# A change to a kernel

A Trainium2 kernel in raw Bass. Each change is traced through the code before it is run; then its result is given, and at the end why.

## The inputs

From the reference program:

~~~python
D_MODEL = 1024
BATCH = 1
SEQ = 256
DEPTH = 2
HEAD_DIM = 64
BLOCK = 128
A_Q_HEADS = 8
A_KV_HEADS = 2
A_GROUP = A_Q_HEADS // A_KV_HEADS
A_WINDOW = 128
B_HEADS = 8
C_HEADS = 16
C_PATTERNS = ((128, 1), (512, 4), (2048, 16))
MEM_LEN = 256
X_HEADS = 4
X_HEAD_DIM = D_MODEL // X_HEADS
D_FF = 2816
RMS_EPS = 1e-6
A_Q_W = A_Q_HEADS * HEAD_DIM
A_KV_W = A_KV_HEADS * HEAD_DIM
B_W = B_HEADS * HEAD_DIM
EVEN_IN = A_Q_W + 2 * A_KV_W + 3 * B_W
EVEN_MIX = A_Q_W + B_W
ODD_IN = 3 * C_HEADS * HEAD_DIM
ODD_MIX = C_HEADS * HEAD_DIM
EPS = 1e-6
A_HEADS = 8
A_DHEAD = 64
A_QK = A_HEADS * 2 * A_DHEAD
A_V = A_HEADS * 2 * A_DHEAD
Q_BLOCK = 128
M_HEADS = 8
M_DQK = 64
M_DV = 128
M_QK = M_HEADS * M_DQK
M_V = M_HEADS * M_DV
CONV_K = 4
CHUNK = 64
F_BIAS_OFFSET = 3.0
FFN_SCALE = 0.5
SPLIT_SIZES = [A_QK, A_QK, A_V, M_QK, M_QK, M_V, M_V, M_HEADS, M_HEADS, 2 * D_MODEL]
SPLIT_IDX = [int(v) for v in np.cumsum(SPLIT_SIZES)[:-1]]
C_IN = int(sum(SPLIT_SIZES))
def setup_inputs(seed=0):
    out = dict(first_inputs(seed))
    for name, value in second_inputs(seed + 1).items():
        if name != "x":
            out[name + "_2"] = value
    return out
def setup_inputs(seed=0):
    import zlib
    import numpy as np
    out = dict(_drawn_inputs(seed))
    spreads = {}
    factors = {'ffn1_norm': 2.839,
     'ev_q_gain': 8.0,
     'ev_k_gain': 8.0,
     'od_q_gain': 8.0,
     'od_k_gain': 8.0,
     'xa_norm': 8.0,
     'xa_mem_norm': 7.409,
     'xa_q_gain': 8.0,
     'xa_k_gain': 8.0,
     'ffn2_norm': 3.619,
     'attn_lam_q1_2': 34.71,
     'conv_b_2': 32.739,
     'igate_b_2': 200.0,
     'gate_b_2': 64.0,
     'ffn2_norm_post_2': 19.989,
     'ev_sinks': 8.0,
     'ffn1_norm_pre_2': 8.0,
     'ffn1_norm_post_2': 8.0,
     'mix_norm_pre_2': 5.994,
     'attn_lam_q2_2': 7.668,
     'attn_lam_k2_2': 8.0,
     'attn_norm_w_2': 8.0,
     'fgate_b_2': 4.374,
     'mlstm_norm_w_2': 8.0,
     'mix_norm_post_2': 8.0,
     'ffn2_norm_pre_2': 5.098}
    for name, (base, spread) in spreads.items():
        noise = np.random.default_rng([zlib.crc32(name.encode()), seed]).standard_normal(out[name].shape)
        drawn = base * np.exp(spread * noise) if base else spread * noise
        out[name] = __import__('jax').numpy.asarray(drawn.astype(out[name].dtype))
    for name, factor in factors.items():
        out[name] = (out[name] * factor).astype(out[name].dtype)
    return out
~~~

## The kernel

This version passes the check below. Parts that the changes do not touch are left out, as marked.

~~~python
import math
from contextlib import ExitStack
import numpy as np
import concourse.bass as bass
from concourse import mybir
F32 = mybir.dt.float32
F32R = mybir.dt.float32r
ALU = mybir.AluOpType
ACT = mybir.ActivationFunctionType
AX = mybir.AxisListType
P = 128
D = 1024
T = 256
C = D // P
DFF = 2816
FJ = DFF // P
HD = 64
# ... lines 18 to 21 left out
RING = 6
# ... lines 23 to 86 left out
class Tally:
    def __init__(self):
        self.count = {}
    def next(self, sem, k=1):
        self.count[sem] = self.count.get(sem, 0) + k
        return self.count[sem]
    def so_far(self, sem):
        return self.count.get(sem, 0)
def build(nc, stream_d, x_d, mem_d, vec_d, con_d, biasa_d, biasc_d, heads_d, out_d, stages=STAGES):
    total = sum(TILES[s] for s, _ in stages)
    with ExitStack() as ctx:
        def sb(name, shape, dt=F32):
            return ctx.enter_context(nc.sbuf_tensor(name, shape, dt))
        def sem(name):
            return ctx.enter_context(nc.semaphore(name))
# ... lines 102 to 125 left out
        w_hi = sb("w_hi", [P, RING, D], F32R)
        w_lo = sb("w_lo", [P, RING, D], F32R)
# ... lines 128 to 134 left out
        mx = sb("mx", [P, 4, 2])
        nmx = sb("nmx", [P, 4, 2])
        rs = sb("rs", [P, 4, 2])
        es = sb("es", [P, 4, 2])
        rr = sb("rr", [P, 4, 2])
        lam = sb("lam", [P, 8])
        lamt = sb("lamt", [P, HD])
# ... lines 142 to 148 stand in the diff
        STAT = 6
        FFN_STAT = 3
        def has_post(stage, index):
            return stage == "mix" or stage == "ffn" and index >= 4
        def gate_up_of(j, after_mixer):
            return bank[4 + 2 * (j % 2)], bank[2 if j == 0 and after_mixer else 5 + 2 * (j % 2)]
        ones = con[:, CON["ones"]:CON["ones"] + P]
# ... lines 156 to 162 left out
        def gain(name, c=0):
            return vec[:, VEC[name] + c:VEC[name] + c + 1]
        def acc(c):
            return bank[c // 2][:, (c % 2) * T:(c % 2 + 1) * T]
        raw_loaded = [sem(f"raw_loaded{i}") for i in range(RAW)]
        hi_split, lo_split, tile_mm, acc_done = sem("hi_split"), sem("lo_split"), sem("tile_mm"), sem("acc_done")
        gate_read, up_read, first_scaled = sem("gate_read"), sem("up_read"), sem("first_scaled")
        silu_done, hmul_done, hhi_done, hlo_done = sem("silu_done"), sem("hmul_done"), sem("hhi_done"), sem("hlo_done")
        x_ready, sq_made, sq_first, sq_second = sem("x_ready"), sem("sq_made"), sem("sq_first"), sem("sq_second")
        ss_ready, root_ready, rstd_ready = sem("ss_ready"), sem("root_ready"), sem("rstd_ready")
        norm_hi, norm_lo, mem_hi, mem_lo = sem("norm_hi"), sem("norm_lo"), sem("mem_hi"), sem("mem_lo")
        rcol_mm, rcol_ready = sem("rcol_mm"), sem("rcol_ready")
        w_evac, v_ready = sem("w_evac"), sem("v_ready")
        hsq, hss, hroot, hrecip, h_bc, qk_ready = (sem("hsq"), sem("hss"), sem("hroot"), sem("hrecip"), sem("h_bc"),
                                                   sem("qk_ready"))
        wide_added = sem("wide_added")
        s_mm, max_done, exp_done, recip_done = sem("s_mm"), sem("max_done"), sem("exp_done"), sem("recip_done")
        p_ready, a_part, a_ready = sem("p_ready"), sem("a_part"), sem("a_ready")
        tr_done, pt_ready = sem("tr_done"), sem("pt_ready")
        o_done, o_hi, o_lo, o_out = sem("o_done"), sem("o_hi"), sem("o_lo"), sem("o_out")
        zb_mm, bounded, tb_ready, sp_ready = sem("zb_mm"), sem("bounded"), sem("tb_ready"), sem("sp_ready")
        af_mm, ex_ready = sem("af_mm"), sem("ex_ready")
        g_x, g_sp, g_rows, gcol_mm, gcol_ready = (sem("g_x"), sem("g_sp"), sem("g_rows"), sem("gcol_mm"),
                                                  sem("gcol_ready"))
        conv_ready, silu_qk = sem("conv_ready"), sem("silu_qk")
        mb_mm, st_mm, d_ready, wt_ready, eb_ready = (sem("mb_mm"), sem("st_mm"), sem("d_ready"), sem("wt_ready"),
                                                     sem("eb_ready"))
        pm_ready, nd_mm, hm_ready = sem("pm_ready"), sem("nd_mm"), sem("hm_ready")
# ... lines 191 to 196 stand in the diff
        x_loaded = [sem(f"x_loaded{half}") for half in range(2)]
        mem_loaded, bias_loaded = sem("mem_loaded"), sem("bias_loaded")
        act_step, dve_step, pool_step, out_done = sem("act_step"), sem("dve_step"), sem("pool_step"), sem("out_done")
        def groups_of(kind):
            if kind == "even":
                return [dict(maps=[([t], [4], slice(HD * m, HD * m + HD), t + 4 * m) for m in range(2)],
                             outs=[(m, HD * m, HD, HD * m, 0) for m in range(2)], dst=[t]) for t in range(4)]
            if kind == "odd":
                return [dict(maps=[([t], [8 + t], slice(HD * m, HD * m + HD), 2 * t + m) for m in range(2)],
                             outs=[(m, P * t + HD * m, HD, HD * m, 0) for m in range(2)], dst=[t]) for t in range(8)]
            if kind == "xa":
                return [dict(maps=[([8 + 2 * h, 9 + 2 * h], [2 * h, 2 * h + 1], slice(0, P), None)],
                             outs=[(0, T * h + P * m, P, 0, T * m) for m in range(2)], dst=[2 * h, 2 * h + 1])
                        for h in range(4)]
            return [dict(maps=[([h], [8 + h], slice(HD * m, HD * m + HD), None) for m in range(2)],
                         outs=[(0, P * h, P, 0, 0)], dst=[h]) for h in range(8)]
        T_BANK, O_BANK = 4, 6
# ... lines 214 to 225 left out
        def head_norm_of(name, i, layer):
            if name in ("evq", "odq"):
                return halves, False, [gain(name)] * 2, 1.0, 1
            if name in ("evk", "odk"):
                return halves, False, [gain(name)] * 2, 1.0 / HD, 0
            if name == "xaq":
                return ones, True, [gain(f"xaq{layer}", e) for e in range(2)], 1.0, 2
            if name == "xak":
                return ones, True, [gain(f"xak{layer}", e) for e in range(2)], 1.0 / T, 0
            if name == "diff":
                return ones[:, 0:32], False, [gain(f"diffw{layer}")] * 2, 1.0 / (P * diff_scale(layer) ** 2), 3 + layer
            return ones[:, 0:32], False, [gain(f"lstmw{layer}", 2 * i + e) for e in range(2)], 1.0 / P, 6
# ... lines 238 to 321 left out
                    5: [("gated", 2)], 6: [("gated", 3)]}.get(k, [])
        def hn_squares(name, g):
            if name in ("diff", "lstm"):
                return sq[:, 4 * (g % 2) + 2:4 * (g % 2) + 4, :]
            return (hmid, sil)[g % 2][:, :, :]
        blk = ctx.enter_context(nc.Block())
        @blk.sync
# ... lines 329 to 339 stand in the diff
                for k in range(RAW):
                    sp.wait_ge(lo_split, i * RAW + (k + 1))
                    load(i * RAW + (RAW + k), k)
# ... lines 343 to 349 stand in the diff
        @blk.tensor
        def _(pe):
            t = Tally()
            at = [0]
            turn = [0]
            last_read = [None, None]
            qk_of = {}
# ... lines 357 to 368 left out
            def mm(out, lhsT, rhs, start, stop, shared=False):
                return nc.tensor.matmul(out, lhsT, rhs, start=start, stop=stop, skip_group_check=shared)
            def wait_split(n):
                pe.wait_ge(hi_split, n + 1)
                pe.wait_ge(lo_split, n + 1)
            def w_tile(n, slot, out, hi, lo, ready=None, beside=0):
                wait_split(n)
                for c in range(C):
                    if ready:
                        ready(c)
                    wh, wl = w_hi[:, slot, c * P:(c + 1) * P], w_lo[:, slot, c * P:(c + 1) * P]
                    if beside and c == 0:
                        mm(out[:, 0:T + beside], wh, both_of[id(hi)][:, c, 0:T + beside], True, False)
                    else:
                        mm(out[:, 0:T], wh, hi[:, c, :], c == 0, False)
                    mm(out[:, 0:T], wh, lo[:, c, :], False, False)
                    last = mm(out[:, 0:T], wl, hi[:, c, :], False, c == C - 1)
                return last.then_inc(tile_mm, 1)
# ... lines 387 to 393 left out
            def first_chunk(outs, n, hi, lo, ready, shared):
                pe.wait_ge(norm_hi, first_high[0])
                parts = [(outs[i], w_hi[:, (n + i) % RING, 0:P], w_lo[:, (n + i) % RING, 0:P]) for i in range(3)]
                for out, wh, wl in parts:
                    mm(out[:, 0:T], wh, hi[:, 0, :], True, False, shared)
                    mm(out[:, 0:T], wl, hi[:, 0, :], False, False, shared)
                ready(0)
                for out, wh, wl in parts:
                    mm(out[:, 0:T], wh, lo[:, 0, :], False, False, shared)
            def three(buf, tiles, where):
                k, n = turn[0] % 2, at[0]
                outs = [bank[i] for i in where or (W_BANKS[k], W_BANKS[1 - k], T_BANK)]
                hi, lo = act_of[buf]
                ready = fresh.pop(buf)
# ... lines 408 to 415 left out
                for c in range(1 if rescaled[0] else 0, C):
                    ready(c)
                    for i in range(3):
                        slot = (n + i) % RING
                        wh, wl = w_hi[:, slot, c * P:(c + 1) * P], w_lo[:, slot, c * P:(c + 1) * P]
# ... lines 421 to 423 left out
                        if c == C - 1:
                            last.then_inc(tile_mm, 1)
# ... lines 426 to 434 left out
            def v_half(buf, half):
# ... lines 436 to 438 left out
                hi, lo = act_of[buf]
# ... lines 440 to 442 left out
                for e in range(4):
                    c = 4 * half + e
                    wh, wl = w_hi[:, slot, e * T:(e + 1) * T], w_lo[:, slot, e * T:(e + 1) * T]
# ... lines 446 to 450 left out
                last.then_inc(tile_mm, 1)
# ... lines 452 to 467 left out
            def keep_going(n):
                for _ in range(n):
                    mm(bank[T_BANK][:, 0:T], ones, con[:, 0:T], True, True)
# ... lines 471 to 497 left out
                return (lambda c: sum_squares(stat) if c == C // 2 else None) if rescaled[0] else None
            def once(s, value):
                return lambda c: pe.wait_ge(s, value) if c == 0 else None
            def ffn(k, after_mixer):
                base = k * FJ
                n0 = at[0]
# ... lines 504 to 509 stand in the diff
                        first_chunk(outs, n0, hi, lo, ready, True)
                    for c in range(1 if rescaled[0] else 0, C):
                        ready(c)
                        for i in range(3):
                            slot = (n0 + i) % RING
                            wh, wl = w_hi[:, slot, c * P:(c + 1) * P], w_lo[:, slot, c * P:(c + 1) * P]
                            mm(outs[i][:, 0:T], wh, hi[:, c, :], c == 0, False, True)
                            mm(outs[i][:, 0:T], wh, lo[:, c, :], False, False, True)
                            last = mm(outs[i][:, 0:T], wl, hi[:, c, :], False, c == C - 1, True)
                            if c == C - 1:
                                last.then_inc(tile_mm, 1)
                def gate_up(n, slot, j, J, beside=0):
                    for part, freed in ((0, gate_read), (1, up_read)):
                        pe.wait_ge(freed, J - 1)
                        w_tile(n + part, (slot + part) % RING, gate_up_of(j, False)[part], hi, lo, None, beside * (1 - part))
                def last_two(n, J):
# ... lines 526 to 528 left out
                    for c in range(C):
                        for e in range(2):
                            slot, jj = (n + e) % RING, 2 * e
                            wh, wl = w_hi[:, slot, c * P:(c + 1) * P], w_lo[:, slot, c * P:(c + 1) * P]
                            mm(acc(c), wh, h[0][:, jj, :], False, False, True)
                            mm(acc(c), wh, h[1][:, jj, :], False, False, True)
                            last = mm(acc(c), wl, h[0][:, jj, :], False, e == 1, True)
                            if c == C - 1:
                                last.then_inc(tile_mm, 1)
                        if c % 2 and c < C - 1:
                            last.then_inc(acc_done, 1)
                def down(n, slot, jj, J, first=False):
                    wait_split(n)
                    pe.wait_ge(hlo_done, J + 1)
                    for c in range(C):
                        out = acc(c)
                        wh, wl = w_hi[:, slot, c * P:(c + 1) * P], w_lo[:, slot, c * P:(c + 1) * P]
                        mm(out, wh, h[0][:, jj, :], first and c % 2 == 0, False, True)
                        mm(out, wh, h[1][:, jj, :], False, False, True)
                        last = mm(out, wl, h[0][:, jj, :], False, False, True)
                    last.then_inc(tile_mm, 1)
                (hi, lo), h = act_of["a"], act_of["b"]
                s0 = n0 % RING
# ... lines 552 to 554 left out
                w_tile(n0 + 3, (s0 + 3) % RING, gate_up_of(1, False)[1], hi, lo, sums_at_half(FFN_STAT), BESIDE)
                gate_up(n0 + 4, (s0 + 4) % RING, 2, base + 2, BESIDE)
                pe.wait_ge(root_ready, t.so_far(root_ready))
                down(n0 + 6, s0, 0, base, first=True)
                gate_up(n0 + 7, (s0 + 1) % RING, 3, base + 3, BESIDE)
                down(n0 + 9, (s0 + 3) % RING, 1, base + 1)
# ... lines 561 to 606 left out
            def head_sums(name, i, layer, a, b):
# ... lines 608 to 624 left out
                else:
                    tiles = range(1 if a == b else 2)
                    outs = [bank[STAT][64 * pair + 32 * e:64 * pair + 32 * e + 32, 0:T] for e in tiles]
# ... lines 628 to 639 left out
            def head_spread(name, layer, group):
# ... lines 641 to 644 left out
                outs = [bank[k] for k in spread_banks(name, group[-1][0]) if k is not None]
# ... lines 646 to 652 left out
                for p, (i, a, b) in enumerate(group):
# ... lines 654 to 656 left out
                    for e in range(1 if a == b else 2):
                        part = slice(64 * p + 32 * e, 64 * p + 32 * e + 32)
# ... lines 659 to 664 left out
            def attention(kind, layer):
# ... lines 666 to 689 left out
                def values(g):
# ... lines 691 to 701 left out
                    outs = groups[g]["outs"]
# ... lines 703 to 727 left out
                def outputs(tile, c0, c1):
                    hi, lo = act_of["a" if kind == "xa" else "b"]
# ... lines 730 to 807 left out
            def lstm(layer):
# ... lines 809 to 819 left out
                def rows(h):
# ... lines 821 to 828 left out
                    part = slice(HD * (h % 2), HD * (h % 2) + HD)
# ... lines 830 to 857 left out
            def tail_part(tile, hi, lo, c0, c1):
# ... lines 859 to 864 left out
                for c in range(c0, c1):
                    wh, wl = w_hi[:, slot, c * P:(c + 1) * P], w_lo[:, slot, c * P:(c + 1) * P]
                    mm(out[:, 0:T], wh, hi[:, c, :], c == 0, False)
                    mm(out[:, 0:T], wh, lo[:, c, :], False, False)
                    last = mm(out[:, 0:T], wl, hi[:, c, :], False, c == C - 1)
                if c1 == C:
                    last.then_inc(tile_mm, 1)
            def mixer(kind, layer):
# ... lines 873 to 884 left out
                for _ in att[0]:
# ... lines 886 to 895 left out
                if kind != "mix":
# ... lines 897 to 899 left out
                    for _ in range(C - 3):
                        w_next("b", x_ready)
# ... lines 902 to 908 left out
                    for u in projection_between(k, layer):
                        unit(*u)
                tail("a", pairs(t.next(sp_lo, 4) - 4), mrg_ready)
                merged = t.next(sp_lo, C) - C
                fresh["b"] = lambda c: pe.wait_ge(sp_lo, merged + c + 1)
                for k in range(C):
                    w_next("b", y_ready)
# ... lines 916 to 924 stand in the diff
                    ffn(index, previous != "ffn")
                else:
                    mixer(stage, index)
                previous = stage
                rescaled[0] = has_post(stage, index)
        @blk.scalar
        def _(act):
# ... lines 932 to 947 left out
            def split(m, raw_slot, slot, count_raw, used=True):
                act.wait_ge(raw_loaded[raw_slot], count_raw)
                if used:
                    act.wait_ge(tile_mm, m - (RING - 1))
                nc.scalar.copy(w_hi[:, slot, :], raw[:, raw_slot, :]).then_inc(hi_split, 1)
            def split_to(m):
                while done[0] < min(m, total):
                    n = done[0]
                    split(n, n % RAW, n % RING, 16 * (n // RAW + 1), n >= RING)
                    done[0] += 1
            def next_tile():
                split_to(at[0] + AHEAD + 1)
# ... lines 960 to 965 left out
            def high(hi, source, name, c, signal):
                nc.scalar.activation(hi[:, c, :], source, ACT.Copy, scale=gain(name, c)).then_inc(signal, 1)
# ... lines 968 to 972 left out
            def square(c, source):
                nc.scalar.activation(sq[:, c, :], source, ACT.Square).then_inc(sq_made, 1)
            def token_scale(factor, e, following):
                scale = rt[:, 0, 0:T]
                root(scale, factor, e)
                if following:
                    act.wait_ge(root_ready, t.so_far(root_ready))
                    nc.scalar.activation(rt[:, 1, 0:T], scale, ACT.Square, scale=math.sqrt(EPS * D / P))\
                        .then_inc(floor_made, 1)
            def pre_root(out, stat=STAT):
                root(out, 1.0 / D, 6 if rescaled[0] else 0, stat)
            def x_high(name, c):
                act.wait_ge(x_ready, t.next(x_ready))
                if name:
                    high(high_of["a"], x[:, c, :], name, c, norm_hi)
                    square(c, x[:, c, :])
            def ffn(k, following, after_mixer):
                base, n0 = k * FJ, at[0]
                def silu(jj, ready, count):
                    act.wait_ge(ready, count)
                    nc.scalar.activation(sil[:, jj, :], sil[:, jj, :], ACT.Silu).then_inc(silu_done, 1)
                def h_high(jj, J, to=None):
                    act.wait_ge(hmul_done, J + 1)
                    nc.scalar.copy(high_of["b"][:, to or jj, :], hmid[:, jj, :]).then_inc(hhi_done, 1)
                def step(u, n, J, splits, last=False):
# ... lines 998 to 1003 left out
                    if not last:
                        act.wait_ge(tile_mm, n + 3)
                    h_high(u, J, 2 if last else None)
                split_to(n0 + 6 if rescaled[0] else n0 + 5)
                pre_root(rstd["x"][:, :], FFN_STAT)
                warm(ACT.Silu)
                split_to(n0 + 7 if rescaled[0] else n0 + 6)
                silu(0, first_scaled, 3 * k + 1)
                split_to(n0 + 7)
                h_high(0, base)
                split_to(n0 + 8)
                silu(1, first_scaled, 3 * k + 3)
                h_high(1, base + 1)
                first = n0 + 4 + AHEAD
                rounds = (FJ - 2) // 4 - 1
                with act.Fori(0, rounds) as i:
                    for u in range(4):
# ... lines 1021 to 1023 left out
                        step(u % 2, i * 12 + (n0 + 4 + 3 * u), i * 4 + (base + 2 + u), splits)
                done[0] = first + 12 * rounds
                for j in range(2 + 4 * rounds, FJ):
                    split_to(n0 + 3 * j + 1 + AHEAD)
                    step(j % 2, n0 + 3 * j - 2, base + j, None, j == FJ - 1)
                at[0] += FFN_TILES
                split_to(at[0] + AHEAD)
                t.next(acc_done, 3)
                if following or k >= 4:
                    warm(ACT.Sqrt)
                if k >= 4:
                    for g in range(C // 2):
                        if g < 3:
                            act.wait_ge(acc_done, t.so_far(acc_done) - 2 + g)
                        else:
                            act.wait_ge(tile_mm, at[0])
                        for c in (2 * g, 2 * g + 1):
                            square(c, acc(c))
                    token_scale(4.0 / D, 5, following)
                for c in range(C):
                    x_high(following, c)
            def unit(kind, *u):
# ... lines 1046 to 1057 left out
                elif kind in ("v", "vh"):
                    _, norm, dst, i = u[:4]
# ... lines 1060 to 1064 left out
                    act.wait_ge(tile_mm, at[0])
# ... lines 1066 to 1085 left out
                elif kind == "hb":
                    name, _, group = u
# ... lines 1088 to 1096 left out
                elif kind == "gated":
                    i = u[0]
                    act.wait_ge(ym_ready, t.next(ym_ready))
                    act.wait_ge(tile_mm, gates_end[0])
# ... lines 1101 to 1118 left out
            def head_root(name, i, layer, a, b):
                _, wide, _, factor, e = head_norm_of(name, i, layer)
# ... lines 1121 to 1136 left out
            def attention(kind, layer):
# ... lines 1138 to 1144 left out
                def exps(g):
                    if g >= 2:
                        act.wait_ge(recip_done, base[recip_done] + g - 1)
                    for m, (_, _, _, head) in enumerate(groups[g]["maps"]):
                        k = 2 * (g % 2) + m
                        act.wait_ge(max_done, base[max_done] + nm * g + m + 1)
                        if kind == "even":
                            nc.scalar.activation(es[:, k, :], nmx[:, k, :], ACT.Exp,
                                                 bias=gain("sinks", head)).then_inc(act_step, 1)
                            t.next(act_step)
                        for b, (lo, hi) in enumerate(spans(kind)):
                            p = score[:, g % 2, m, lo:hi]
                            source, sign = (bank[2 * (g % 2)][:, lo:hi], 1.0) if kind == "xa" else (p, -1.0)
# ... lines 1158 to 1163 left out
                def turned(g, m):
# ... lines 1165 to 1168 left out
                    nc.scalar.copy(pt[:, ts % 2, 0:cols], bank[T_BANK][:, 0:cols]).then_inc(pt_ready, 1)
# ... lines 1170 to 1248 left out
            def merge_gates(layer, c0, c1):
                for c in range(c0, c1):
                    nc.scalar.activation(z[:, 32 + c, :], z[:, 32 + c, :], ACT.Sigmoid,
                                         bias=gain(f"gateb{layer}", c)).then_inc(gate_ready, 1)
            def mixer(kind, layer, following):
# ... lines 1254 to 1262 left out
                for _ in att[0]:
# ... lines 1264 to 1269 left out
                if kind != "mix":
                    for c in range(C):
# ... lines 1272 to 1274 left out
                        if c:
                            x_high(following, c - 1)
                    turn[0] += C if kind == "even" else C - 1
                    x_high(following, C - 1)
# ... lines 1279 to 1290 left out
                def part(k):
                    act.wait_ge(mrg_ready, t.next(mrg_ready))
                    nc.scalar.copy(high_of["b"][:, k, :], z[:, 16 + k, :]).then_inc(sp_hi, 1)
                for k in range(C):
                    next_tile()
                    if k:
                        part(k - 1)
                part(C - 1)
                for k in range(C):
                    next_tile()
                    out = bank[W_BANKS[(turn[0] + k) % 2]][:, 0:T]
                    act.wait_ge(tile_mm, at[0])
                    square(k, out)
                    nc.scalar.copy(z[:, 8 + k, :], out).then_inc(y_ready, 1)
# ... lines 1305 to 1316 stand in the diff
            act.wait_ge(par_loaded, 16)
            split_to(AHEAD)
            previous = "ffn"
            for (stage, index), following in zip(stages, gains_after(stages)):
                if stage == "ffn":
                    ffn(index, following, previous != "ffn")
                else:
                    mixer(stage, index, following)
# ... lines 1325 to 1327 left out
        def _(dve):
# ... lines 1329 to 1337 left out
            def chain(ins):
                ins.then_inc(dve_step, 1)
                dve.wait_ge(dve_step, t.next(dve_step))
            def minus(out, a, hi):
                return nc.vector.tensor_tensor(out, a, hi.bitcast(F32), ALU.subtract)
            def split(m, raw_slot, slot):
                dve.wait_ge(hi_split, m + 1)
                minus(w_lo[:, slot, :], raw[:, raw_slot, :], w_hi[:, slot, :]).then_inc(lo_split, 1)
            def split_to(m):
                while done[0] < min(m, total):
                    split(done[0], done[0] % RAW, done[0] % RING)
                    done[0] += 1
            def next_tile():
                split_to(at[0] + AHEAD + 1)
# ... lines 1352 to 1359 left out
            def low(hi, lo, source, name, c, made, signal):
                dve.wait_ge(made, t.next(made))
                nc.vector.scalar_tensor_tensor(lo[:, c, :], source, gain(name, c), hi[:, c, :].bitcast(F32),
                                               ALU.mult, ALU.subtract).then_inc(signal, 1)
            def add_squares():
                base = t.so_far(sq_made)
                t.next(sq_made, C)
                for c in range(C // 2 + 1, C):
                    dve.wait_ge(sq_made, base + c + 1)
                    chain(nc.vector.tensor_tensor(sq[:, C // 2, :], sq[:, C // 2, :], sq[:, c, :], ALU.add))
                dve.wait_ge(sq_first, t.next(sq_first))
                nc.vector.tensor_tensor(sq[:, C // 2, :], sq[:, C // 2, :], sq[:, 0, :], ALU.add).then_inc(sq_second, 1)
# ... lines 1372 to 1376 left out
            def fold_squares():
                dve.wait_ge(sq_made, t.next(sq_made, C))
                for n in (4, 2, 1):
                    chain(nc.vector.tensor_tensor(sq[:, 0:n, :], sq[:, 0:n, :], sq[:, n:2 * n, :], ALU.add))
                dve.wait_ge(floor_made, t.next(floor_made))
                nc.vector.tensor_tensor(sq[:, 0, :], sq[:, 0, :], rt[:, 1, 0:T], ALU.add).then_inc(sq_second, 1)
            def part_of_squares():
                base = t.so_far(sq_made)
                for c in range(1, C - 2):
                    dve.wait_ge(sq_made, base + c + 1)
                    ins = nc.vector.tensor_tensor(sq[:, 0, :], sq[:, 0, :], sq[:, c, :], ALU.add)
# ... lines 1388 to 1392 left out
            def restore_x():
                for c in range(C):
                    ins = nc.vector.tensor_tensor(x[:, c, :], x[:, c, :], rstd["m"][:, :], ALU.mult)
                    if c < C - 1:
                        ins.then_inc(dve_step, 1)
                        t.next(dve_step)
                chain(ins)
            def residual(c, source, factor):
                nc.vector.scalar_tensor_tensor(x[:, c, :], source, factor, x[:, c, :], ALU.mult, ALU.add)\
                    .then_inc(x_ready, 1)
            def last_norm(source, name):
                r = rt[:, 0, 0:T]
                factors(r)
                temp = z[:, 16:24, :]
# ... lines 1407 to 1421 stand in the diff
                temp = z[:, 16:24, :]
                def scaled(c):
                    if c == 0 or not shared and c < C:
                        chain(nc.vector.tensor_tensor(temp[:, c, :], x[:, c, :], rt[:, 0, 0:T], ALU.mult))
                def add(c):
                    if c and shared:
                        dve.wait_ge(x_scaled, t.next(x_scaled))
                    nc.vector.scalar_tensor_tensor(x[:, c, :], source(c), gain(name, c), temp[:, c, :], ALU.mult, ALU.add)\
                        .then_inc(x_ready, 1)
                scaled(0)
                add(0)
                for c in range(C):
                    scaled(c + 1)
                    if c + 1 < C:
                        add(c + 1)
                    x_low(following, c, fold_squares)
            def ffn(k, following, after_mixer):
                base, n0 = k * FJ, at[0]
                r = rstd["x"][:, :]
                def gate_scale(j, n):
                    dve.wait_ge(tile_mm, n + 1)
                    nc.vector.tensor_tensor(sil[:, j % 2, :], gate_up_of(j, after_mixer)[0][:, 0:T], r, ALU.mult)\
                        .then_inc(gate_read, 1)
                def up_scale(j, n):
                    dve.wait_ge(tile_mm, n + 1)
                    nc.vector.tensor_tensor(hmid[:, j % 2, :], gate_up_of(j, after_mixer)[1][:, 0:T], r, ALU.mult)\
                        .then_inc(up_read, 1)
                def raw_copy(out, source, n, signal):
                    dve.wait_ge(tile_mm, n + 1)
                    nc.vector.tensor_copy(out, source).then_inc(signal, 1)
                def rescale(part, signal, count):
                    dve.wait_ge(signal, count)
                    nc.vector.tensor_tensor(part, part, r, ALU.mult).then_inc(first_scaled, 1)
                def product(jj, J, ready=up_read, count=None):
                    dve.wait_ge(ready, count or J + 1)
                    dve.wait_ge(silu_done, J + 1)
                    nc.vector.tensor_tensor(hmid[:, jj, :], sil[:, jj, :], hmid[:, jj, :], ALU.mult)\
# ... lines 1459 to 1473 left out
                split_to(n0 + 5)
# ... lines 1475 to 1516 left out
                else:
                    for c in range(C):
                        if c < 6:
                            dve.wait_ge(acc_done, t.so_far(acc_done) + c // 2 + 1)
                        else:
                            dve.wait_ge(tile_mm, at[0])
# ... lines 1523 to 1527 left out
            def unit(kind, *u):
                if kind == "w":
                    norm, tile = u[1:3]
                    out = bank[u[3] if len(u) > 3 else W_BANKS[turn[0] % 2]]
                    dve.wait_ge(tile_mm, at[0] + 1)
                    if tile in stick_queries:
                        nc.vector.scalar_tensor_tensor(z[:, tile, :], out[:, 0:T], HD ** -0.5, rstd[norm][:, :],
                                                       ALU.mult, ALU.mult).then_inc(w_evac, 1)
                    else:
                        nc.vector.tensor_tensor(z[:, tile, :], out[:, 0:T], rstd[norm][:, :], ALU.mult).then_inc(w_evac, 1)
# ... lines 1538 to 1540 left out
                elif kind == "trio":
                    _, norm, tiles, where = u
                    n, k = at[0], turn[0] % 2
                    outs = [bank[i] for i in where or (W_BANKS[k], W_BANKS[1 - k], T_BANK)]
# ... lines 1545 to 1548 left out
                    dve.wait_ge(tile_mm, n + 3)
                    for i, tile in enumerate(tiles):
                        if i == 2:
                            next_tile()
                        nc.vector.tensor_tensor(z[:, tile, :], outs[i][:, 0:T], rstd[norm][:, :], ALU.mult).then_inc(w_evac, 1)
# ... lines 1554 to 1588 left out
            def head_reciprocal(name, i, layer, a, b):
# ... lines 1590 to 1607 left out
                nc.vector.scalar_tensor_tensor(z[:, a, :], z[:, a, :], gains[0], r, ALU.mult, ALU.mult).then_inc(dve_step, 1)
                t.next(dve_step)
                nc.vector.scalar_tensor_tensor(z[:, b, :], z[:, b, :], gains[1], r, ALU.mult, ALU.mult).then_inc(qk_ready, 1)
                t.next(qk_ready)
            def head_scale(name, layer, group):
                outs = [bank[k] for k in spread_banks(name, group[-1][0]) if k is not None]
# ... lines 1614 to 1617 left out
                for p, (i, a, b) in enumerate(group):
                    gains = head_norm_of(name, i, layer)[2]
                    for e, tile in enumerate((a,) if a == b else (a, b)):
                        r = outs[2 * p + e][:, 0:T] if len(outs) == 4 else outs[e][:, p * T:(p + 1) * T]
                        last = nc.vector.scalar_tensor_tensor(z[:, tile, :], z[:, tile, :], gains[e], r, ALU.mult, ALU.mult)
                        if e == 0 and a != b:
                            last.then_inc(dve_step, 1)
# ... lines 1625 to 1627 left out
            def attention(kind, layer):
# ... lines 1629 to 1634 left out
                def biased(g):
                    for m, (_, _, _, head) in enumerate(groups[g]["maps"]):
# ... lines 1637 to 1639 left out
                        if kind == "xa":
                            chain(nc.vector.tensor_reduce(mx[:, k, :], src.rearrange("p (b n) -> p b n", b=2), AX.X, ALU.max))
                            nc.vector.tensor_scalar(nmx[:, k, :], mx[:, k, :], -1.0, None, ALU.mult).then_inc(max_done, 1)
# ... lines 1643 to 1645 left out
                        for b, (lo, hi) in enumerate(spans(kind)):
# ... lines 1647 to 1650 left out
                            if b == 0:
                                last.then_inc(dve_step, 1)
# ... lines 1653 to 1665 left out
                def combine(g):
                    dve.wait_ge(a_part, base[a_part] + g + 1)
                    dve.wait_ge(recip_done, base[recip_done] + g + 1)
                    for b, (lo, hi) in enumerate(spans(kind)):
                        p0, p1 = (score[:, g % 2, m, lo:hi] for m in range(2))
                        last = nc.vector.scalar_tensor_tensor(p0, p0, rr[:, 2 * (g % 2), b:b + 1], p1, ALU.mult, ALU.add)
                        if b == 0:
                            last.then_inc(dve_step, 1)
# ... lines 1674 to 1718 left out
            def gates(layer, step):
                xf, e, g, m = hmid[0:8, 0, :], hmid[0:8, 1, :], sil[0:8, 0, :], sil[0:8, 1, :]
                if step == 0:
# ... lines 1722 to 1726 left out
                    nc.vector.tensor_scalar(xf, xf, vec[0:8, VEC[f"fb{layer}"]:VEC[f"fb{layer}"] + 1], -1.0,
                                            ALU.add, ALU.mult).then_inc(g_x, 1)
# ... lines 1729 to 1740 left out
                else:
                    hi, lo = xf.bitcast(F32R), z[0:8, 48, :]
# ... lines 1743 to 1764 left out
            def lstm(layer):
# ... lines 1766 to 1768 left out
                def distance(h):
# ... lines 1770 to 1773 left out
                    nc.vector.scalar_tensor_tensor(w[:, 0:T], rows[:, 0:T], gcol[:, h:h + 1], future[:, 0:T],
                                                   ALU.subtract, ALU.add).then_inc(dve_step, 1)
                    t.next(dve_step)
                    nc.vector.scalar_tensor_tensor(w[:, T:T + P], rows[:, P:T], gcol[:, 8 + h:9 + h], future[:, T:T + P],
                                                   ALU.subtract, ALU.add).then_inc(d_ready, 1)
                def result(h):
# ... lines 1780 to 1784 left out
                    nc.vector.tensor_copy(z[:, 8 + h, :], nd[:, 0:T]).then_inc(dve_step, 1)
                    t.next(dve_step)
                    nc.vector.scalar_tensor_tensor(den2[:, h, :], e, EPS, e, ALU.mult, ALU.mult).then_inc(hm_ready, 1)
# ... lines 1788 to 1802 left out
            def mixer(kind, layer, following):
# ... lines 1804 to 1824 left out
                if kind != "mix":
                    for c in range(C):
                        next_tile()
                        dve.wait_ge(tile_mm, at[0])
# ... lines 1829 to 1831 left out
                        x_low(following, c - 1)
                    x_low(following, C - 1)
                    t.next(x_ready, C)
# ... lines 1835 to 1838 left out
                for k in range(C):
                    for u in projection_between(k - 1, layer):
                        unit(*u)
                    dve.wait_ge(tile_mm, at[0] + 1)
                    dve.wait_ge(gate_ready, base + k + 1)
                    nc.vector.tensor_tensor(z[:, 16 + k, :], bank[W_BANKS[turn[0] % 2]][:, 0:T], z[:, 32 + k, :],
                                            ALU.mult).then_inc(mrg_ready, 1)
# ... lines 1846 to 1848 left out
                def part(k):
                    dve.wait_ge(sp_hi, t.next(sp_hi))
                    minus(low_of["b"][:, k, :], z[:, 16 + k, :], high_of["b"][:, k, :]).then_inc(sp_lo, 1)
                for k in range(C):
                    next_tile()
                    dve.wait_ge(tile_mm, at[0])
                    dve.wait_ge(gate_ready, base + C + k + 1)
                    chain(nc.vector.tensor_tensor(z[:, 40 + k, :], bank[W_BANKS[turn[0] % 2]][:, 0:T], z[:, 40 + k, :],
                                                  ALU.mult))
                    turn[0] += 1
                    dve.wait_ge(mrg_ready, first + C)
                    nc.vector.tensor_tensor(z[:, 16 + k, :], z[:, 16 + k, :], z[:, 40 + k, :], ALU.add)\
                        .then_inc(mrg_ready, 1)
                    if k:
                        part(k - 1)
                part(C - 1)
                squares = t.so_far(sq_made)
                def square_added(c):
                    dve.wait_ge(sq_made, squares + c + 1)
                    return nc.vector.tensor_tensor(sq[:, 0, :], sq[:, 0, :], sq[:, c, :], ALU.add)
# ... lines 1869 to 1874 left out
                        restore_x()
                    if 2 <= k < C - 1:
                        chain(square_added(k - 1))
                dve.wait_ge(y_ready, t.next(y_ready, C))
                post_norm(lambda c: z[:, 8 + c, :], f"mixpost{layer}", following, False)
                t.next(x_ready, C)
            for k, value in enumerate((EPS, HD * EPS, T * EPS, EPS / diff_scale(0) ** 2, EPS / diff_scale(1) ** 2,
# ... lines 1882 to 1892 stand in the diff
            t.next(dve_step)
            split_to(AHEAD)
            previous = "ffn"
            for (stage, index), following in zip(stages, gains_after(stages)):
                if stage == "ffn":
                    ffn(index, following, previous != "ffn")
                else:
                    mixer(stage, index, following)
# ... lines 1901 to 1903 left out
        def _(pool):
# ... lines 1905 to 1911 left out
            def add_squares():
                base = t.so_far(sq_made)
                t.next(sq_made, C)
                for c in range(1, C // 2):
                    pool.wait_ge(sq_made, base + c + 1)
                    ins = nc.gpsimd.tensor_tensor(sq[:, 0, :], sq[:, 0, :], sq[:, c, :], ALU.add)
# ... lines 1918 to 1920 left out
            def unit(kind, *u):
# ... lines 1922 to 1926 left out
                elif kind == "mem":
                    base = t.so_far(sq_made)
                    t.next(sq_made, C)
                    for c in range(1, C):
                        pool.wait_ge(sq_made, base + c + 1)
                        ins = nc.gpsimd.tensor_tensor(sq[:, 0, :], sq[:, 0, :], sq[:, c, :], ALU.add)
# ... lines 1933 to 1935 left out
                elif kind == "hs":
                    g = t.next(hsq) - 1
                    if u[0] in ("xaq", "xak") and u[:2] != ("xak", 3):
                        s = hn_squares(u[0], g)
                        pool.wait_ge(hsq, g + 1)
                        nc.gpsimd.tensor_tensor(s[:, 0, :], s[:, 0, :], s[:, 1, :], ALU.add).then_inc(wide_added, 1)
                elif kind == "hn" and u[0] in ("xaq", "xak"):
                    t.next(qk_ready)
                elif kind == "hb":
                    for _, a, b in u[2]:
                        qk_of[a] = qk_of[b] = t.next(qk_ready)
                elif kind == "gated":
# ... lines 1948 to 1952 left out
                    nc.gpsimd.tensor_tensor(out, out, z[:, 24 + 2 * i:26 + 2 * i, :], ALU.mult).then_inc(ym_ready, 1)
# ... lines 1954 to 1995 left out
            def spread(n, pieces, out, source, size, signal):
                for i in range(pieces):
                    pool.wait_ge(tile_mm, n + 8 * i + 1)
                    pool.dma_start(out[:, size * i:size * (i + 1), :], source[:, size * i:size * (i + 1), :])\
                        .then_inc(signal, 16)
            qk_of = {}
            n0 = 0
            for half in range(2):
                pool.wait_ge(x_loaded[half], 16)
# ... lines 2005 to 2008 left out
            for (stage, index), following in zip(stages, gains_after(stages)):
                if stage == "ffn" and index == 0:
                    spread(n0, 2, mem, mem_d, C // 2, mem_loaded)
                    spread(n0 + 16, 3, bias_tiles("even"), biasa_d.rearrange("p (a t) -> p a t", t=T), 4, bias_loaded)
                if stage == "ffn" and index == 1:
                    pool.wait_ge(x_ready, t.so_far(x_ready))
                    pool.dma_start(heads[:, :], heads_d.bitcast(F32R)).then_inc(heads_loaded, 16)
                    spread(n0, 6, bias_tiles("odd"), biasc_d.rearrange("p (a t) -> p a t", t=T), 4, bias_loaded)
                n0 += TILES[stage]
# ... lines 2018 to 2025 left out
                    for h in range(8):
                        for u in lstm_between(h, index):
                            unit(*u)
                    for k in range(C):
                        for u in projection_between(k, index):
                            unit(*u)
                t.next(x_ready, C)
# ... lines 2033 to 2038 stand in the diff
                elif following:
                    add_squares()
def kernel(**inputs):
    import numpy as _np
    import concourse.bacc as _bacc
    from concourse import mybir as _mybir
    from concourse.bass_utils import run_bass_kernel_spmd as _run
# ... lines 2046 to 2147 left out
~~~

## The check

Each version is built for the chip and then run in the instruction-level simulator with its race detector on. The run must end, and the outputs must be finite and agree with the reference within bounds. A version can fail by a data race, a semaphore race, a deadlock, NaN or inf, wrong values, a read of memory that it has not written, or a refusal by the build. The simulator fills memory that was never written with NaN and refuses most reads of bytes that still belong to an earlier tile.

## Change 1, to the kernel above

~~~diff
--- before.py
+++ after.py
@@ -142,7 +142,7 @@
         eps = sb("eps", [P, 7])
         one = sb("one", [P, 1])
         warmed = sb("warmed", [P, 1])
-        n_consts = 8
+        n_consts = 9
         x_updates = C * len(stages)
         bank = [ctx.enter_context(nc.psum_tensor(f"bank{i}", [P, 512], F32)) for i in range(8)]
         W_BANKS = (5, 7)
@@ -191,6 +191,7 @@
         mo_ready, ym_ready, lam_sum, lam_exp = sem("mo_ready"), sem("ym_ready"), sem("lam_sum"), sem("lam_exp")
         sp_hi, sp_lo, gate_ready, mrg_ready = sem("sp_hi"), sem("sp_lo"), sem("gate_ready"), sem("mrg_ready")
         y_ready, floor_made = sem("y_ready"), sem("floor_made")
+        y_scaled, x_summed = sem("y_scaled"), sem("x_summed")
         x_scaled, filled = sem("x_scaled"), sem("filled")
         gain_loaded, par_loaded, con_loaded = sem("gain_loaded"), sem("par_loaded"), sem("con_loaded")
         heads_loaded = sem("heads_loaded")
@@ -329,11 +330,11 @@
         def _(sp):
             def load(n, slot):
                 sp.dma_start(raw[:, slot, :], stream_d[n]).then_inc(raw_loaded[slot], 16)
-            for n in range(3):
-                load(n, n)
-            for half in range(2):
-                part = slice(half * C // 2, (half + 1) * C // 2)
-                sp.dma_start(x[:, part, :], x_d[:, part, :]).then_inc(x_loaded[half], 16)
+            load(0, 0)
+            sp.dma_start(x[:, 0:C // 2, :], x_d[:, 0:C // 2, :]).then_inc(x_loaded[0], 16)
+            load(1, 1)
+            load(2, 2)
+            sp.dma_start(x[:, C // 2:C, :], x_d[:, C // 2:C, :]).then_inc(x_loaded[1], 16)
             load(3, 3)
             rounds = (total - RAW) // RAW
             with sp.Fori(0, rounds) as i:
@@ -343,7 +344,10 @@
             for n in range(RAW + rounds * RAW, total):
                 sp.wait_ge(lo_split, n - RAW + 1)
                 load(n, n % RAW)
-            for c in range(C):
+            for c in range(C - 3, C):
+                sp.wait_ge(x_summed, c - C + 4)
+                sp.dma_start(out_d[:, c, :], x[:, c, :]).then_inc(out_done, 16)
+            for c in range(C - 3):
                 sp.wait_ge(x_ready, x_updates - C + c + 1)
                 sp.dma_start(out_d[:, c, :], x[:, c, :]).then_inc(out_done, 16)
             sp.wait_ge(out_done, 16 * C)
@@ -504,6 +508,19 @@
                 ready = each(norm_lo)
                 def first_three():
                     outs = [*gate_up_of(0, after_mixer), gate_up_of(1, after_mixer)[0]]
+                    if k == 0:
+                        for half in range(2):
+                            for i in range(3):
+                                wait_split(n0 + i)
+                                for c in range(half * C // 2, (half + 1) * C // 2):
+                                    ready(c)
+                                    wh, wl = w_hi[:, i, c * P:(c + 1) * P], w_lo[:, i, c * P:(c + 1) * P]
+                                    mm(outs[i][:, 0:T], wh, hi[:, c, :], c == 0, False, True)
+                                    mm(outs[i][:, 0:T], wh, lo[:, c, :], False, False, True)
+                                    last = mm(outs[i][:, 0:T], wl, hi[:, c, :], False, c == C - 1, True)
+                                if half:
+                                    last.then_inc(tile_mm, 1)
+                        return
                     for i in range(3):
                         wait_split(n0 + i)
                     if rescaled[0]:
@@ -916,9 +933,9 @@
                 sum_of_all()
                 keep_going(5)
                 t.next(x_ready, C)
-            pe.wait_ge(hi_split, 1)
-            for _ in range(20):
-                mm(bank[T_BANK][:, 0:T], w_hi[:, 0, 0:P], w_hi[:, 0, 0:T], True, True)
+            pe.wait_ge(dve_step, n_consts)
+            for _ in range(9):
+                mm(bank[T_BANK][:, 0:T], z[:, 0, 0:P], z[:, 0, :], True, True)
             previous = "ffn"
             for stage, index in stages:
                 if stage == "ffn":
@@ -1305,12 +1322,14 @@
                 token_scale(1.0 / D, 0, following)
                 for c in range(C):
                     x_high(following, c)
-            split_to(3)
+            split_to(1)
             act.wait_ge(dve_step, n_consts)
             act.wait_ge(gain_loaded, 16)
             for c in range(C):
                 act.wait_ge(x_loaded[2 * c // C], 16)
                 high(high_of["a"], x[:, c, :], "ffn0", c, norm_hi)
+                if c == C // 2 - 1:
+                    split_to(3)
             for c in range(C):
                 square(c, x[:, c, :])
             warm(ACT.Sqrt)
@@ -1407,15 +1426,17 @@
                 def add(c):
                     dve.wait_ge(dve_step, base + c + 1)
                     nc.vector.tensor_tensor(x[:, c, :], temp[:, c, :], x[:, c, :], ALU.add).then_inc(x_ready, 1)
+                def scaled(c):
+                    return nc.vector.scalar_tensor_tensor(temp[:, c, :], source(c), gain(name, c), r, ALU.mult, ALU.mult)
                 t.next(sq_made, C)
                 base = t.so_far(dve_step)
-                t.next(dve_step, C)
-                for c in range(C + 1):
-                    if c < C:
-                        nc.vector.scalar_tensor_tensor(temp[:, c, :], source(c), gain(name, c), r, ALU.mult, ALU.mult)\
-                            .then_inc(dve_step, 1)
-                    if c:
-                        add(c - 1)
+                t.next(dve_step, C - 3)
+                for c in range(3):
+                    scaled(C - 3 + c).then_inc(y_scaled, 1)
+                for c in range(C - 3):
+                    scaled(c).then_inc(dve_step, 1)
+                for c in range(C - 3):
+                    add(c)
             def post_norm(source, name, following, shared):
                 t.next(sq_made, C)
                 dve.wait_ge(root_ready, t.next(root_ready))
@@ -1882,11 +1903,14 @@
                                        4 * EPS, 1e-30)):
                 nc.vector.memset(eps[:, k:k + 1], value).then_inc(dve_step, 1)
             nc.vector.memset(one[:, :], 1.0).then_inc(dve_step, 1)
+            nc.vector.memset(z[:, 0, :], 1.0).then_inc(dve_step, 1)
             t.next(dve_step, n_consts)
-            split_to(3)
+            split_to(1)
             dve.wait_ge(gain_loaded, 16)
             for c in range(C):
                 dve.wait_ge(x_loaded[2 * c // C], 16)
+                if c == C // 2:
+                    split_to(3)
                 x_low("ffn0", c)
             dve.wait_ge(par_loaded, 16)
             nc.vector.tensor_scalar(nsink[:, :], vec[:, VEC["sinks"]:VEC["sinks"] + 8], -1.0, None, ALU.mult).then_inc(dve_step, 1)
@@ -2033,6 +2057,11 @@
                 t.next(root_ready, 2 if stage == "even" else 1)
                 if has_post(stage, index):
                     t.next(sq_made, 2 * C if following else C)
+                    if not following:
+                        for c in range(3):
+                            pool.wait_ge(y_scaled, c + 1)
+                            out = x[:, C - 3 + c, :]
+                            nc.gpsimd.tensor_tensor(out, z[:, 16 + C - 3 + c, :], out, ALU.add).then_inc(x_summed, 1)
                     pool.wait_ge(root_ready, t.next(root_ready))
                     for c in range(1, C if following and stage == "ffn" else 0):
                         nc.gpsimd.tensor_tensor(z[:, 16 + c, :], x[:, c, :], rt[:, 0, 0:T], ALU.mult).then_inc(x_scaled, 1)
~~~

### Trace

1. The hunks, in order.
 - `n_consts` goes from 8 to 9.
 - Semaphores `y_scaled` and `x_summed` are new.
 - SP start: load 0, x half 0, loads 1 and 2, x half 1, load 3.
 - SP end: tiles 5, 6, 7 of `x` go out after `x_summed`, then tiles 0 to 4 after `x_ready`.
 - PE `first_three`: for `k == 0`, an order by halves over three banks.
 - PE warm-up: nine matmuls on `z[:, 0, :]`, behind `dve_step`.
 - ACT and DVE start: one split, half of x, splits to 3, the other half.
 - DVE `last_norm`: tiles 5 to 7 are scaled with `y_scaled`; tiles 0 to 4 are scaled and added with `x_ready`.
 - DVE constants: a memset of `z[:, 0, :]`.
 - Pool: three adds into `x[:, 5..7, :]`, signalled on `x_summed`.

2. Does the constant count hold? The `enumerate` tuple fills `eps` with seven columns, `one` adds one, and the memset of `z[:, 0, :]` adds one. That makes 9 increments of `dve_step`, equal to `n_consts` and to `t.next(dve_step, n_consts)`. The later `chain` values therefore start at 10 as they should.

3. Are the warm-up operands written first? `pe.wait_ge(dve_step, n_consts)` needs all nine memsets, and only DVE raises `dve_step`, so `z[:, 0, 0:P]` and `z[:, 0, :]` hold 1.0 before the read. The output is `bank[4]`, which gate tile 0 then uses with `start` true on the same PE queue. The Trainium skill's tensor engine page says matmuls start and complete in program order. The next shown writer of `z[:, 0, :]` is an evacuation in a mixer, behind a `tile_mm` count that comes after the warm-up. This access is ordered.

4. Can the new start-up order block?
 - ACT: hi split 0, `high` 0 to 3 behind `x_loaded[0]`, hi splits 1 and 2, `high` 4 to 7 behind `x_loaded[1]`.
 - DVE: lo split 0 after `hi_split` 1, `x_low` 0 to 3 after `norm_hi`, then at `c == 4` lo splits 1 and 2 after `hi_split` 2 and 3, then `x_low` 4 to 7.
 - SP issues all of these DMAs without a wait, and each has its own semaphore.
 No engine waits here on something queued behind its own waiter, so the start moves forward.

5. Does `first_three` by halves accumulate rightly? With `previous = "ffn"`, `after_mixer` is false, so the outputs are `bank[4]`, `bank[5]` and `bank[6]`, three separate banks. Half 0 runs i = 0, 1, 2 over c = 0 to 3, with `start` only at c = 0. Half 1 runs c = 4 to 7, with `stop` on the third matmul at c = 7. `start` is raised once per bank, so no other group's bits are cleared. `tile_mm` rises once per tile, in the order i = 0, 1, 2, as `gate_scale` and `up_scale` count it.
 `ready(c)` is now called three times per c instead of once. The body of `each` is left out; if it waits on a value computed from c, the repeats are harmless. That place stays open and carries no weight here.

6. The end of the kernel, on DVE. For C = 8, `scaled(5)`, `scaled(6)`, `scaled(7)` raise `y_scaled` to 1, 2, 3. `scaled(0..4)` raise `dve_step` by 5, matching `t.next(dve_step, C - 3)`. `add(c)` for c = 0 to 4 waits for `base + c + 1` and ends `.then_inc(x_ready, 1)`. `last_norm` thus gives `x_ready` five increments, where it gave eight before.

7. Pool's adds. For c = 0, 1, 2, `pool.wait_ge(y_scaled, c + 1)` precedes a read of `z[:, 21 + c, :]`, which is `temp[:, 5 + c, :]` because `temp = z[:, 16:24, :]`. The operands are SBUF slices `[128, 256]` in fp32, so no PSUM is touched and GpSimd may do it. DVE adds only tiles 0 to 4, so the two engines write disjoint parts of `x`. SP waits `x_summed` for 1, 2, 3 before sending tiles 5, 6, 7. The data path for those tiles closes.

8. Who waits on `x_ready` in the last stage? SP is adapted: with N stages, `x_updates = 8N`, and c = 0 to 4 waits for `8N - 7` up to `8N - 3`, the last value the five increments give. It does not ask for `8N - 2` or more. SP's loop therefore ends.

9. What of ACT? Its `ffn` ends with
 `for c in range(C):` / `x_high(following, c)`,
 at the level of the function and not inside any test on `following`. `x_high` begins
 `act.wait_ge(x_ready, t.next(x_ready))`
 and only afterwards has `if name:`. With `following` empty the copy and the square are skipped, but the wait is still issued. The change touches neither place.

10. The numbers. ACT's tally takes 8 per stage: the `ffn` loop calls `x_high` for c = 0 to 7, the printed attention mixers call it for c - 1 and then for C - 1, and the `mix` branch ends with the same loop. Before the last stage the tally stands at `8(N - 1)`, which agrees with one increment per tile from `residual` and from `post_norm`'s `add`. In the last `ffn` the eight waits ask for `8N - 7, 8N - 6, ..., 8N`. Waits c = 0 to 4 are met at `8N - 3`. Wait c = 5 asks for `8N - 2`.

11. Can anything else raise `x_ready` to `8N - 2`? Pool's three adds signal `x_summed`, not `x_ready`. The shown writers of `x_ready` are DVE's `residual`, `post_norm` and `last_norm`, and the last stage uses only the last of these. Before the change, `add(c)` ran for eight tiles, reached `8N`, and met ACT's final waits; SP's old final wait for `x_updates` confirms that total. After the change three increments are gone, and ACT's waits for them stay.

12. Is that branch the one taken at the end? `last_norm` takes `source` and `name` and no `following`; Pool's new code stands under `if has_post(...)` and `if not following`, and SP counts on exactly five increments. The call site of `last_norm` is left out, but all three changed engines agree that the final stage is a post-normed one with nothing following. An `ffn` with index 4 or more fits this and runs ACT's loop. If the last stage were `mix`, its ACT branch also ends in `x_high(following, c)` for all c.

13. Weighing. Nothing before the tail is shown to fail: the warm-up, the split order, the banks and Pool's adds all close, and the calls to `ready` stay open for want of their body. The tail fault does not depend on timing: ACT's sixth final wait asks for a count that no instruction produces. All output DMAs may well finish, yet ACT's queue never ends and the run cannot end. The forecast is a hang on the scalar engine at `x_ready >= 8N - 2`.

Verdict before the run: it deadlocks (chance of passing: 4 in 100).

### Result

The version deadlocked.

~~~text
DeadlockException: Deadlock detected!
simulate(): machine quiescent with 5 timeline(s) still parked — deadlock:
  The program has branches, so an instruction said to be still to come may never run.
  Core 0: ACT is stuck at I-17930 (EventSemaphore): x_ready (Sem115) is 109 and must be >= 110. Everything found on this core that adds to it has run; DVE I-23491 (TensorTensor, kernel.py:1428) is the last in program order.
  Core 0: PE is stuck at I-24059 (EventSemaphore, just after kernel.py:374): barrier_Pool_Activation_PE_DVE_SP_release (Sem97) is 0 and must be >= 1. PL I-24066 (EventSemaphore) would add 4, but comes 1 instruction after I-24065, where PL is stuck.
  Core 0: PL is stuck at I-24065 (EventSemaphore, just after kernel.py:2064): barrier_Pool_Activation_PE_DVE_SP_gather (Sem96) is 3 and must be >= 4. ACT I-24056 (Drain) would add 1, but comes 2 instructions after I-17930, where ACT is stuck.
  Core 0: SP is stuck at I-24063 (EventSemaphore, just after kernel.py:352): barrier_Pool_Activation_PE_DVE_SP_release (Sem97) is 0 and must be >= 1. PL I-24066 (EventSemaphore) would add 4, but comes 1 instruction after I-24065, where PL is stuck.
  Core 0: DVE is stuck at I-24061 (EventSemaphore, just after kernel.py:1428): barrier_Pool_Activation_PE_DVE_SP_release (Sem97) is 0 and must be >= 1. PL I-24066 (EventSemaphore) would add 4, but comes 1 instruction after I-24065, where PL is stuck.
~~~

## Trying a fix

Steps 9 to 11 found it: ACT's line says `x_ready` is 109 and must be >= 110, which is `8N - 2` for N = 14. The other four engines' lines show only the closing barrier. The repair must drop `x_high`'s wait where `name` is empty.

~~~diff
--- before.py
+++ after.py
@@ -1000,6 +1000,7 @@
                 root(out, 1.0 / D, 6 if rescaled[0] else 0, stat)
             def x_high(name, c):
-                act.wait_ge(x_ready, t.next(x_ready))
+                count = t.next(x_ready)
                 if name:
+                    act.wait_ge(x_ready, count)
                     high(high_of["a"], x[:, c, :], name, c, norm_hi)
                     square(c, x[:, c, :])
~~~

With an empty `name`, `x_high` issues no access, so its wait guarded nothing; the tally still advances by one per tile and all named calls keep their waits. ACT can then reach the closing barrier, where the other four engines already stand. SP still waits for every output DMA. The remaining risk is a wrong value in Pool's adds that the deadlock hid, but `y_scaled` and `x_summed` order those. Chance of passing: 90 in 100.

The patched version passed the check.

The run confirms that the version ends, free of races and with values in bounds; the patched version was not run on a chip. The patch cures the fault and gives up no overlap and no part of the change. "The repair must drop" is too strong: keeping ACT's waits for tiles 0 to 4 only would also match the count. The start-up and tail hunks passed together, and no run tested one alone.

## Why change 1 failed

The rule is that a wait for at least a count ends only if the increments that arrive add up to that count; it follows from the code and the run. Before the change `add` ran for all eight tiles in `last_norm`, so ACT's unneeded waits were met. A chip would hang too (not run): the Trainium skill's page on debugging hangs names unsatisfiable semaphore waits as a cause.

The trace in hindsight. Steps 9 to 11 decided it and hold: ACT's unconditional wait, the value it asks for, and the search for another writer of `x_ready`. Step 5 left the repeated `ready(c)` calls open because the body of `each` is left out. The patched version passed with those repeats in place, so that doubt is settled for the simulator. Step 12 inferred the last stage, as the call of `last_norm` is left out; the message's `add` line supports it. The trace named no second fault, and the run of the patched version showed none.

To carry over. When part of a producer's work moves to another engine with a new semaphore, list every wait on the old semaphore, including those whose guarded work is skipped, and compare the last value asked with the increments that remain.
